# A change to a kernel

A Trainium2 kernel in Tile. Each change is traced through the code before it is run; then its result is given, and at the end why.

## The inputs

From the reference program:

~~~python
D_MODEL = 1024
BATCH = 1
SEQ = 512
DEPTH = 2
D_MIX = D_MODEL
N_MIXERS = 4
G_WIDTH = D_MIX // N_MIXERS
HEAD_DIM = 64
N_GROUP_HEADS = G_WIDTH // HEAD_DIM
D_FF = 2816
RMS_EPS = 1e-6
POOL_WINDOWS = (2, 4, 8, 16)
POOL_CH = G_WIDTH // len(POOL_WINDOWS)
RWKV_HEADS = N_GROUP_HEADS
RWKV_N = HEAD_DIM
RWKV_W_RANK = 64
RWKV_A_RANK = 32
RWKV_G_RANK = 64
RWKV_SIZES = (G_WIDTH, G_WIDTH, G_WIDTH, RWKV_W_RANK, RWKV_A_RANK, RWKV_G_RANK)
RWKV_COLS = sum(RWKV_SIZES)
RWKV_LN_EPS = 64e-5
NSA_HEADS = N_GROUP_HEADS
NSA_CMP_LEN = 32
NSA_CMP_STRIDE = 16
NSA_CMP_HIDDEN = 128
NSA_SEL_BLOCK = 64
NSA_TOP_N = 16
NSA_WINDOW = 512
NSA_QBLK = 64
NSA_FORCE_BONUS = 1e4
NSA_NEG = -1e9
NSA_SIZES = (G_WIDTH,) + (HEAD_DIM,) * 6 + (3 * NSA_HEADS,)
NSA_COLS = sum(NSA_SIZES)
CONV_WIDTH = 3
CONV_COLS = 3 * G_WIDTH
P_SIZES = (G_WIDTH, RWKV_COLS, NSA_COLS, CONV_COLS)
P_TOTAL = sum(P_SIZES)
kernel_name = "hybrid_parallel_heads_block"
~~~

The reference program's inputs, by name, type and shape:

~~~text
x: float32 [1, 512, 1024]
ffn1_norm: float32 [2, 1024]
ffn1_w_gate: float32 [2, 1024, 2816]
ffn1_w_up: float32 [2, 1024, 2816]
ffn1_w_down: float32 [2, 2816, 1024]
mix_norm: float32 [2, 1024]
w_in: float32 [2, 1024, 2604]
pool_w: float32 [2, 4, 64, 64]
pool_scale: float32 [2, 256]
rwkv_mu: float32 [2, 928]
rwkv_w0: float32 [2, 256]
rwkv_w_up: float32 [2, 64, 256]
rwkv_a0: float32 [2, 256]
rwkv_a_up: float32 [2, 32, 256]
rwkv_g_up: float32 [2, 64, 256]
rwkv_k_k: float32 [2, 256]
rwkv_k_a: float32 [2, 256]
rwkv_r_k: float32 [2, 4, 64]
rwkv_ln_w: float32 [2, 256]
rwkv_ln_b: float32 [2, 256]
nsa_q_norm: float32 [2, 64]
nsa_k_norm: float32 [2, 3, 64]
nsa_cmp_pos: float32 [2, 32, 64]
nsa_cmp_k_w1: float32 [2, 2048, 128]
nsa_cmp_k_w2: float32 [2, 128, 64]
nsa_cmp_v_w1: float32 [2, 2048, 128]
nsa_cmp_v_w2: float32 [2, 128, 64]
conv_w: float32 [2, 3, 256]
w_out: float32 [2, 1024, 1024]
ffn2_norm: float32 [2, 1024]
ffn2_w_gate: float32 [2, 1024, 2816]
ffn2_w_up: float32 [2, 1024, 2816]
ffn2_w_down: float32 [2, 2816, 1024]
~~~

## The kernel

This version passes the check below. Parts that the changes do not touch are left out, as marked.

~~~python
import math
from contextlib import ExitStack
import numpy as np
import concourse.bass as bass
import concourse.tile as tile
from concourse import mybir
from concourse._compat import with_exitstack
F32 = mybir.dt.float32
F32R = mybir.dt.float32r
I32 = mybir.dt.int32
AF = mybir.ActivationFunctionType
ALU = mybir.AluOpType
AX = mybir.AxisListType
PSUM = bass.MemoryType.PSUM
P = 128
DEPTH = 2
D = 1024
S = 512
FF = 2816
NF = FF // P
NFH = NF // 2
NCH = D // P
HD = 64
C = 64
NC = S // C
NEG = -1e9
RMS_EPS = 1e-6
LN_EPS = 64e-5
DECAY = math.exp(-0.5)
GELU_A = 0.044715
GELU_B = math.sqrt(2.0 / math.pi)
NAMES = ["L0", "L1", "k0", "r0", "v0", "k1", "r1", "v1", "q0", "q1", "KS", "VS", "KV",
         "a0", "a1", "c0", "u0", "b0", "c1", "u1", "b1"]
NT = len(NAMES)
def _layout(entries):
    off, pos = {}, 0
    for name, width in entries:
        off[name] = (pos, width)
        pos += width
    return off, pos
CST, NCST = _layout([
    ("ident", 128), ("bd", 128), ("ind", 6 * 32), ("bias", 512), ("cbias", 512), ("rv", 16),
    ("msk", 128), ("off1", 64), ("rmask", 512), ("pfix", 32), ("pinv", 2), ("sc", 1), ("ones", 1), ("slq", 2), ("sl", 16),
])
VEC, NVEC = _layout([
    ("g1", 8), ("gm", 8), ("g2", 8), ("mu", 8), ("w0", 2), ("a0", 2), ("kk", 2), ("ka", 2), ("rk", 2),
    ("lnw", 2), ("lnb", 2), ("qw", 1), ("kw", 1), ("kc", 1), ("conv", 6), ("ps", 2), ("pos", 16),
])
MAT, NMAT = _layout([("wg", 256), ("aup", 256), ("pw", 256), ("w2k", 128), ("w2v", 64)])
def _constants():
    c = np.zeros((P, NCST), np.float32)
    def put(name, a):
        o, w = CST[name]
        c[:, o:o + w] = np.asarray(a, np.float32).reshape(P, w)
    p = np.arange(P)
    put("ident", np.eye(P))
    put("bd", (p[:, None] // 64) == (p[None] // 64))
    ind = np.zeros((P, 6, 32))
    for i in range(6):
        ind[p, i, 2 * i + p // 64] = 1.0
    put("ind", ind)
    slopes = 2.0 ** (-8.0 * np.arange(1, 5) / 4)
    rel = np.arange(512)[None] - 384 - p[:, None]
    put("bias", np.where(rel <= 0, rel, NEG * 256))
    t = 128 * np.arange(4)[None] + p[:, None]
    n = np.arange(32)
    dist = t[:, :, None, None] - (16 * n + 31)[None, None, None]
    ok = (dist >= 0) & (n < 31)
    put("cbias", np.where(ok, -dist + 0 * slopes[None, None, :, None], NEG * 256))
    rv = np.ones((P, 4, 4))
    rv[:31, 0] = 0.0
    put("rv", rv)
    s = p % 64
    put("msk", np.concatenate([s[:, None] < np.arange(64)[None], s[:, None] <= np.arange(64)[None]], 1))
    tb = np.arange(64) // 16
    sb = s // 16
    put("off1", (sb[:, None] % 2 == 0) & (tb[None] == sb[:, None] + 1))
    put("rmask", np.broadcast_to((np.arange(512) % 64 != 0)[None], (P, 512)))
    win = np.stack([np.where(p < 64, 2, 4), np.where(p < 64, 8, 16)], 1)
    tt = np.arange(16)
    put("pfix", 1.0 / np.minimum(tt[None, None] + 1, win[:, :, None]))
    put("pinv", 1.0 / win)
    put("sc", np.where(p < 64, 1.0, 0.5))
    put("ones", np.ones((P, 1)))
    put("slq", np.stack([np.where(p < 64, 0.125 / slopes[2 * j], 0.125 / slopes[2 * j + 1]) for j in range(2)], 1))
    put("sl", np.broadcast_to(np.tile(slopes, 4)[None], (P, 16)))
    return c
class Net:
    def __init__(self, ctx, tc):
        self.ctx, self.tc, self.nc = ctx, tc, tc.nc
        pool = lambda name, bufs, **kw: ctx.enter_context(tc.tile_pool(name=name, bufs=bufs, **kw))
        self.cst = pool("cst", 1)
        self.vp = pool("vp", 2)
        self.hp = pool("hp", 1)
        self.wst = pool("wst", 2)
        self.wsp = pool("wsp", 2)
        self.sm = pool("sm", 2)
        self.tp = pool("tp", 6)
        self.ps = pool("ps", 1, space=PSUM)
        self.dr = pool("dr", 1, space=bass.MemoryType.DRAM)
        self.n = 0
    def nm(self, s):
        self.n += 1
        return f"{s}_{self.n}"
    def psum(self, tag, bufs):
        return self.ps.tile([P, 512], F32, tag=tag, name=self.nm(tag), bufs=bufs)
    def pd(self):
        return self.psum("d", 2)
    def pr(self):
        return self.psum("r", 2)
    def pn(self):
        return self.psum("n", 2)
    def tmp(self):
        return self.tp.tile([P, 528], F32, tag="t", name=self.nm("t"))
    def small(self, n, tag, dt=F32, bufs=2):
        return self.sm.tile([P, n], dt, tag=tag, name=self.nm(tag), bufs=bufs)
    def constants(self, cst):
        t = self.cst.tile([P, NCST], F32, tag="cst", name="cst")
        self.nc.sync.dma_start(t, cst)
        self.c = {k: t[:, o:o + w] for k, (o, w) in CST.items()}
        self.ident = self.c["ident"]
# ... lines 122 to 124 left out
        for g in range(2):
            self.adram.append(self.dr.tile([64, 1040], F32, tag=f"a{g}", name=f"adram{g}"))
            t = self.dr.tile([2, 64, 1040], F32, tag=f"t{g}", name=f"tdram{g}")
            for k in range(2):
                for q in range(4):
                    self.nc.sync.dma_start(t[k, 16 * q:16 * q + 16].rearrange("b (s w) -> (b s) w", w=130),
                                           zero[:, 0:130])
            self.tdram.append(t)
        self.ind = self.c["ind"].rearrange("p (a b) -> p a b", b=32)
    def vectors(self, vec, mat):
        nc = self.nc
        v = self.vp.tile([P, NVEC], F32, tag="vec", name=self.nm("vec"))
        nc.sync.dma_start(v, vec)
        m = self.vp.tile([P, NMAT], F32, tag="mat", name=self.nm("mat"), bufs=1)
        nc.sync.dma_start(m, mat)
        d = self.vp.tile([P, 24], F32, tag="der", name=self.nm("der"))
        self.v = {k: v[:, o:o + w] for k, (o, w) in VEC.items()}
        self.m = {k: m[:, o:o + w] for k, (o, w) in MAT.items()}
        self.om = d[:, 0:8]
        nc.vector.tensor_scalar(self.om, self.v["mu"], -1.0, 1.0, ALU.mult, ALU.add)
        self.hw0 = d[:, 8:10]
        nc.vector.tensor_scalar(self.hw0, self.v["w0"], 0.5, None, ALU.mult)
        self.ha0 = d[:, 10:12]
        nc.vector.tensor_scalar(self.ha0, self.v["a0"], 0.5, None, ALU.mult)
        self.hka = d[:, 12:14]
        nc.vector.tensor_scalar(self.hka, self.v["ka"], 0.5, None, ALU.mult)
        self.oka = d[:, 14:16]
        nc.vector.tensor_scalar(self.oka, self.v["ka"], -0.5, 1.0, ALU.mult, ALU.add)
        self.q8 = d[:, 16:18]
        nc.vector.tensor_scalar(self.q8, self.c["slq"], self.v["qw"], None, ALU.mult)
    def rsqrt(self, v, y, shape):
        nc = self.nc
        n = int(np.prod(shape[1:]))
        i = self.small(n, f"ri{n}", I32)
        h = self.small(n, f"rh{n}")
        u = self.small(n, f"ru{n}")
        nc.vector.tensor_scalar(i, v.bitcast(I32), 1, None, ALU.logical_shift_right)
        nc.vector.tensor_scalar(y.bitcast(I32), i, -1, 0x5F3759DF, ALU.mult, ALU.add)
        nc.vector.tensor_scalar(h, v, -0.5, None, ALU.mult)
        for _ in range(3):
            nc.vector.tensor_mul(u, y, y)
            nc.vector.tensor_mul(u, u, h)
            nc.vector.scalar_tensor_tensor(y, u, 1.5, y, ALU.add, ALU.mult)
    def wload(self, src, n):
        w = self.wst.tile([P, 2048], F32, tag="w", name=self.nm("w"))
        self.nc.sync.dma_start(w[:, :n], src)
        return w
    def split(self, w, n):
        hi = self.wsp.tile([P, 1024], F32R, tag="wh", name=self.nm("wh"))
        lo = self.wsp.tile([P, 1024], F32R, tag="wl", name=self.nm("wl"))
        self.nc.scalar.copy(hi[:, :n], w)
        self.nc.vector.tensor_sub(lo[:, :n], w, hi[:, :n].bitcast(F32))
        return hi, lo
    def mm3(self, ps, wh, wl, xh, xl, n, first=True, last=True):
        for k in range(n):
            sl = slice(k * P, (k + 1) * P)
            self.nc.tensor.matmul(ps, wh[:, sl], xh[:, k], start=(first and k == 0), stop=False)
            self.nc.tensor.matmul(ps, wh[:, sl], xl[:, k], start=False, stop=False)
            self.nc.tensor.matmul(ps, wl[:, sl], xh[:, k], start=False, stop=(last and k == n - 1))
    def sumsq(self, c):
        nc = self.nc
        if c == 0:
            nc.scalar.activation(self.sq, self.x[:, 0], AF.Square)
            return
        t = self.tmp()[:, :S]
        nc.scalar.activation(t, self.x[:, c], AF.Square)
        nc.vector.tensor_add(self.sq, self.sq, t)
    def norm(self, g):
        nc = self.nc
        st = self.pd()
        for i in range(4):
            nc.tensor.matmul(st[:, i:i + 1], self.sq[:, i * P:(i + 1) * P], self.c["ones"],
                             start=True, stop=True)
        v = self.small(4, "nv")
        nc.vector.tensor_scalar(v, st[:, 0:4], 1.0 / D, RMS_EPS, ALU.mult, ALU.add)
        y = self.small(4, "ny")
        self.rsqrt(v, y, [P, 4])
        bc = self.pd()
        for i in range(4):
            nc.tensor.transpose(bc[:, i * P:(i + 1) * P], y[:, i:i + 1].to_broadcast([P, P]), self.ident)
        hh = self.hp.tile([P, NCH, S], F32R, tag="hh", name=self.nm("hh"))
        hl = self.hp.tile([P, NCH, S], F32R, tag="hl", name=self.nm("hl"))
        for c in range(NCH):
            t = self.tmp()[:, :S]
            nc.vector.scalar_tensor_tensor(t, self.x[:, c], g[:, c:c + 1], bc, ALU.mult, ALU.mult)
            nc.scalar.copy(hh[:, c], t)
            nc.vector.tensor_sub(hl[:, c], t, hh[:, c].bitcast(F32))
        return hh, hl
    def ffn(self, g, wgu, wd, last=False):
        nc = self.nc
        hh, hl = self.norm(g)
        wgu = wgu.rearrange("p f a -> p (f a)")
        with self.tc.tile_pool(name=self.nm("ap"), bufs=1) as ap:
            for half in range(2):
                ah = ap.tile([P, NFH, S], F32R, tag="ah", name=self.nm("ah"))
                al = ap.tile([P, NFH, S], F32R, tag="al", name=self.nm("al"))
                for f in range(NFH):
                    ff = half * NFH + f
                    w = self.wload(wgu[:, ff * 2048:(ff + 1) * 2048], 2048)
                    pg, pu = self.pd(), self.pr()
                    for ps, o in ((pg, 0), (pu, 1024)):
                        wh, wl = self.split(w[:, o:o + 1024], 1024)
                        self.mm3(ps, wh, wl, hh, hl, NCH)
                    th = self.tmp()[:, :S]
                    nc.scalar.activation(th, pg, AF.Tanh, scale=0.5)
                    nc.vector.scalar_tensor_tensor(th, th, 1.0, pg, ALU.add, ALU.mult)
                    a = self.tmp()[:, :S]
                    nc.vector.tensor_mul(a, th, pu)
                    nc.scalar.copy(ah[:, f], a)
                    nc.vector.tensor_sub(al[:, f], a, ah[:, f].bitcast(F32))
                for d in range(NCH):
                    w = self.wload(wd[:, half, d], NFH * P)
                    ps = self.pd() if d % 2 == 0 else self.pn()
                    for a, b in ((0, 6), (6, NFH)):
                        wh, wl = self.split(w[:, a * P:b * P], (b - a) * P)
                        self.mm3(ps, wh, wl, ah[:, a:b], al[:, a:b], b - a, a == 0, b == NFH)
                    nc.vector.scalar_tensor_tensor(self.x[:, d], ps, 0.25, self.x[:, d], ALU.mult, ALU.add)
                    if half == 1:
                        if last:
                            nc.sync.dma_start(self.out[d * P:(d + 1) * P], self.x[:, d])
                        else:
                            self.sumsq(d)
    def mix(self, win, wout, cmpk, cmpv):
        nc = self.nc
        hh, hl = self.norm(self.v["gm"])
        nc.gpsimd.dma_start(self.xd, self.x)
        self.xes.close()
        win = win.rearrange("p t a -> p (t a)")
        state = {"w": None}
        def tilep(i):
            if i % 2 == 0:
                n = min(2, NT - i) * 1024
                state["w"] = self.wload(win[:, i * 1024:i * 1024 + n], n)
            ps = self.pd()
            o = (i % 2) * 1024
            wh, wl = self.split(state["w"][:, o:o + 1024], 1024)
            self.mm3(ps, wh, wl, hh, hl, NCH)
            return ps
        with ExitStack() as es:
            self.mp = es.enter_context(self.tc.tile_pool(name=self.nm("mp"), bufs=1))
            self.mixers(tilep, cmpk, cmpv)
        self.open_x()
        for d in range(NCH):
            nc.gpsimd.dma_start(self.x[:, d], self.xd[:, d])
        for d in range(NCH):
            if d % 2 == 0:
                w = self.wload(wout[:, d:d + 2].rearrange("p d a -> p (d a)"), 2048)
            o = (d % 2) * 1024
            wh, wl = self.split(w[:, o:o + 1024], 1024)
            ps = self.pd() if d % 2 == 0 else self.pn()
            self.mm3(ps, wh, wl, self.yh, self.yl, NCH)
            nc.vector.tensor_add(self.x[:, d], self.x[:, d], ps)
            self.sumsq(d)
    def open_x(self):
        self.xes = ExitStack()
        xp = self.xes.enter_context(self.tc.tile_pool(name=self.nm("xp"), bufs=1))
        self.sq = xp.tile([P, S], F32, tag="sq", name=self.nm("sq"))
        self.x = xp.tile([P, NCH, S], F32, tag="x", name=self.nm("x"))
    def mt(self, name, shape, dt=F32, bufs=None):
        kw = {} if bufs is None else {"bufs": bufs}
        return self.mp.tile(shape, dt, tag=name, name=self.nm(name), **kw)
    def yt(self, c):
        t = self.mt(f"y{c}", [P, S])
        self.y[c] = t
        return t
    def mixers(self, tilep, cmpk, cmpv):
        nc = self.nc
        self.y = {}
        sh = {}
        for i in range(8):
            ps = tilep(i)
            sh[NAMES[i]] = self.shift(ps, i)
        rw = Rwkv(self, sh)
        for j in range(2):
            rw.prep(j)
        rw.half(0)
        raw = {}
        for i in range(8, 13):
            ps = tilep(i)
            t = self.ring() if NAMES[i] in ("VS", "KV") else self.mt(NAMES[i], [P, S])
            nc.scalar.copy(t, ps)
            raw[NAMES[i]] = t
        units = self.nsa(raw, sh["L1"], cmpk, cmpv)
        rw.half(1)
        for j in range(2):
            self.pool(j, tilep(13 + j))
        for j in range(2):
            self.conv(j, tilep, 15 + 3 * j)
        self.yh = self.hp.tile([P, NCH, S], F32R, tag="hh", name=self.nm("yh"))
        self.yl = self.hp.tile([P, NCH, S], F32R, tag="hl", name=self.nm("yl"))
        for c in (0, 1, 6, 7):
            self.put(c, slice(0, S), self.y[c])
        for g in range(2):
            for _ in rw.chain(g):
                for _ in range(3):
                    next(units, None)
            rw.out(g)
        for _ in units:
            pass
    def put(self, c, sl, src):
        self.nc.scalar.copy(self.yh[:, c, sl], src)
        self.nc.vector.tensor_sub(self.yl[:, c, sl], src, self.yh[:, c, sl].bitcast(F32))
    def ring(self):
        return self.mt("s", [P, S], bufs=4)
    def uring(self):
        return self.mt("u", [P, 16 + S], bufs=4)
    def shift(self, ps, i):
        nc = self.nc
        name = NAMES[i]
        m = self.tmp()
        nc.gpsimd.memset(m[:, 0:1], 0.0)
        nc.scalar.activation(m[:, 1:S + 1], ps, AF.Copy, scale=self.v["mu"][:, i:i + 1])
        if name[0] == "L":
            t = self.mt(name, [P, S])
        else:
            self.rkv = self.mt("rkv", [P, C + S], bufs=5)
            t = self.rkv[:, C:]
            if name == "v0":
                self.v0 = self.rkv
                nc.gpsimd.memset(self.v0[:, 0:C], 0.0)
        nc.vector.scalar_tensor_tensor(t, ps, self.om[:, i:i + 1], m[:, 0:S], ALU.mult, ALU.add)
        return t
    def headnorm(self, sqs, rows, eps, psum):
        nc = self.nc
        pst = psum()
        for i, (sq, k) in enumerate(sqs):
            nc.tensor.matmul(pst[0:32], self.ind[:, k], sq, start=(i == 0), stop=(i == len(sqs) - 1))
        st = self.tmp()[0:32, :S]
        nc.scalar.copy(st, pst[0:32])
        pt = psum()
        for i in range(4):
            nc.tensor.transpose(pt[:, i * 32:(i + 1) * 32], st[:, i * P:(i + 1) * P], self.ident[0:32, 0:32])
        v = self.small(4 * rows, f"hv{rows}")
        y = self.small(4 * rows, f"hy{rows}")
        src = pt[:, 0:128].rearrange("p (i r) -> p i r", r=32)[:, :, 0:rows]
        v3 = v.rearrange("p (i r) -> p i r", r=rows)
        if eps is None:
            nc.vector.tensor_scalar(v3, src, 1e-24, None, ALU.max)
        else:
            nc.vector.tensor_scalar(v3, src, 1.0 / HD, eps, ALU.mult, ALU.add)
        self.rsqrt(v, y, [P, 4 * rows])
        out = []
        for _, k in sqs:
            b = psum()
            for i in range(4):
                o = rows * i + 2 * k
                w = self.mt("bc", [P, 2, HD])
                nc.gpsimd.tensor_copy(w, y[:, o:o + 2].unsqueeze(2).to_broadcast([P, 2, HD]))
                nc.tensor.transpose(b[:, i * P:(i + 1) * P], w.rearrange("p a b -> p (a b)"), self.ident)
            out.append(b)
        return out
    def nsa(self, raw, L1, cmpk, cmpv):
        nc = self.nc
        v, c = self.v, self.c
        Q = [raw["q0"], raw["q1"]]
        KS, VS, KV = raw["KS"], raw["VS"], raw["KV"]
        VT = self.mt("VT", [P, 4, P])
        pv = self.pn()
        for i in range(4):
            nc.tensor.transpose(pv[:, i * P:(i + 1) * P], VS[:, i * P:(i + 1) * P], self.ident)
        nc.scalar.copy(VT.rearrange("p a b -> p (a b)"), pv)
        self.blocks = self.cmp_blocks(KV)
        sqs = []
        for k, t in enumerate(Q + [KS]):
            sq = self.ring()
            nc.scalar.activation(sq, t, AF.Square)
            sqs.append((sq, k))
        pst = self.pn()
        for i, (sq, k) in enumerate(sqs):
            nc.tensor.matmul(pst[0:32], self.ind[:, k], sq, start=(i == 0), stop=(i == 2))
        st = self.ring()[0:32, :S]
# ... lines 396 to 413 left out
        KW = self.mt("KW", [P, S])
# ... lines 415 to 417 left out
        pg = self.pn()
# ... lines 419 to 435 left out
            nc.vector.tensor_tensor_reduce(sc[:, :w], pq[:, :w], c["bias"][:, S - w:S],
                                           -(2.0 ** (-2 * (h + 1))), 3.0e38, ALU.add, ALU.min, mx)
# ... lines 438 to 464 left out
        def run():
            prev = None
            for u in units:
                sc = scores(*u)
                if prev is not None:
                    values(*prev)
                prev = (sc, *u)
                yield
            values(*prev)
# ... lines 474 to 494 left out
    def compress(self, Q, cmpk, cmpv, gh):
# ... lines 496 to 498 left out
        for which, src in ((0, cmpk), (1, cmpv)):
# ... lines 500 to 516 left out
            nc.vector.tensor_mul(u, u, x)
            pt = self.pn()
            nc.tensor.transpose(pt[:, 0:32], u, self.ident[0:32, 0:32])
            hT = self.mt(f"hT{which}", [P, 4, 32])
            for r in range(1 if which == 0 else 4):
                nc.scalar.copy(hT[:, r], pt[:, 0:32])
            hid.append(hT)
        pk = self.pn()
        nc.tensor.matmul(pk[0:32, 0:P], hid[0][:, 0], self.m["w2k"], start=True, stop=True)
        kc = self.mt("kc", [32, P])
        nc.scalar.copy(kc, pk[0:32, 0:P])
        kq = self.mt("kq", [32, P])
        ss = self.small(1, "kss")
        nc.gpsimd.memset(ss, 1.0)
        nc.scalar.activation(kq[:, 0:64], kc[:, 0:64], AF.Square, accum_out=ss[0:32])
        nc.vector.tensor_scalar(ss, ss, 1.0 / HD, RMS_EPS, ALU.mult, ALU.add)
        rs = self.small(1, "krs")
        self.rsqrt(ss, rs, [P, 1])
        nc.vector.tensor_scalar(kc, kc, rs[0:32], None, ALU.mult)
        pt = self.pn()
        nc.tensor.transpose(pt[:, 0:32], kc, self.ident[0:32, 0:32])
        kbd = self.mt("kbd", [P, 2, 32])
        nc.gpsimd.memset(kbd, 0.0)
        for hf in range(2):
            hs = slice(64 * hf, 64 * hf + 64)
            nc.vector.tensor_scalar(kbd[hs, hf], pt[hs, 0:32], v["kc"][hs], None, ALU.mult)
        pv = self.pn()
        nc.tensor.matmul(pv[:, 0:64], hid[1].rearrange("p a b -> p (a b)"), self.m["w2v"], start=True, stop=True)
        vc = self.mt("vc", [P, 2, 2, HD])
        nc.gpsimd.memset(vc, 0.0)
        for h in range(4):
            hs = slice(32 * h, 32 * h + 32)
            nc.scalar.copy(vc[hs, h // 2, h % 2], pv[hs, 0:64])
        pq = self.pn()
        for i in range(4):
            for j in range(2):
                o = (2 * i + j) * 64
                nc.tensor.matmul(pq[:, o:o + 64], Q[j][:, i * P:(i + 1) * P], kbd.rearrange("p a b -> p (a b)"),
                                 start=True, stop=True)
        E = self.mt("PC", [P, 4, 4, 32])
        ef = E.rearrange("p i h n -> p (i h n)")
        e3 = E.rearrange("p i h n -> p (i h) n")
        bc = lambda a: a.unsqueeze(2).to_broadcast([P, 16, 32])
        nc.vector.tensor_add(ef, pq, c["cbias"])
        nc.vector.tensor_mul(e3, e3, bc(c["sl"]))
        mx = self.small(16, "cmx")
        nc.vector.tensor_reduce(mx, e3, AX.X, ALU.max)
        nc.vector.tensor_sub(e3, e3, bc(mx))
        nc.scalar.activation(ef, ef, AF.Exp)
        sm = self.small(16, "csm")
        nc.vector.tensor_reduce(sm, e3, AX.X, ALU.add)
        nc.vector.reciprocal(sm, sm)
        nc.vector.tensor_mul(sm, sm, c["rv"])
        nc.vector.tensor_mul(sm.rearrange("p (i h) -> p i h", h=4), sm.rearrange("p (i h) -> p i h", h=4), gh[:, :, :, 0])
        nc.vector.tensor_mul(e3, e3, bc(sm))
        return E, vc
    def conv(self, j, tilep, i):
        nc = self.nc
        cw = self.v["conv"]
        pc = tilep(i)
        ct = self.uring()[:, :S]
        nc.scalar.copy(ct, pc)
        pu = tilep(i + 1)
        z = self.uring()[:, :S + 2]
        nc.gpsimd.memset(z[:, 0:2], 0.0)
        nc.vector.tensor_mul(z[:, 2:], ct, pu)
        t = self.yt(6 + j)
        nc.scalar.activation(t, z[:, 0:S], AF.Copy, scale=cw[:, j:j + 1])
        for w in (1, 2):
            nc.vector.scalar_tensor_tensor(t, z[:, w:w + S], cw[:, 2 * w + j:2 * w + j + 1], t, ALU.mult, ALU.add)
        pb = tilep(i + 2)
        nc.vector.tensor_mul(t, t, pb)
    def pool(self, j, pa):
        nc = self.nc
        u = self.uring()
        nc.gpsimd.memset(u[:, 0:16], 0.0)
        nc.scalar.copy(u[:, 16:], pa)
        a = self.uring()
        b = self.uring()
        add = nc.gpsimd.tensor_add
        add(a[:, 1:], u[:, 1:], u[:, :-1])
        nc.gpsimd.memset(a[:, 0:1], 0.0)
        if j == 1:
            nc.gpsimd.memset(b[:, 0:2], 0.0)
            add(b[:, 2:], a[:, 2:], a[:, :-2])
            nc.gpsimd.memset(a[:, 0:4], 0.0)
            add(a[:, 4:], b[:, 4:], b[:, :-4])
        sh = 2 if j == 0 else 8
# ... lines 605 to 611 left out
        pp = self.pn()
        nc.tensor.matmul(pp, self.m["pw"][:, j * P:(j + 1) * P], tot, start=True, stop=True)
        nc.scalar.activation(self.yt(j), pp, AF.Copy, scale=self.v["ps"][:, j:j + 1])
class Rwkv:
    def __init__(self, net, sh):
        self.net, self.sh = net, sh
        nc = net.nc
        self.T0 = sh["L0"]
        nc.scalar.activation(self.T0, self.T0, AF.Tanh, scale=net.c["sc"])
# ... lines 621 to 629 left out
    def prep(self, j):
        net = self.net
        nc, v, c, sh, sav = net.nc, net.v, net.c, self.sh, self.sav
        js = slice(j * P, (j + 1) * P)
        k, r, vv = sh[f"k{j}"], sh[f"r{j}"], sh[f"v{j}"]
        psw = net.pr()
        nc.tensor.matmul(psw, net.m["wg"][0:64, js], self.T0[0:64], start=True, stop=True)
        lw = net.tmp()[:, :S]
        nc.scalar.activation(lw, psw, AF.Tanh, bias=net.hw0[:, j:j + 1], scale=0.5)
        nc.vector.tensor_scalar(lw, lw, -0.5 * DECAY, -0.5 * DECAY, ALU.mult, ALU.add)
        psa = net.pr()
        nc.tensor.matmul(psa, net.m["aup"][0:32, js], sh["L1"][0:32], start=True, stop=True)
        tha = net.tmp()[:, :S]
        nc.scalar.activation(tha, psa, AF.Tanh, bias=net.ha0[:, j:j + 1], scale=0.5)
        cs = net.tmp()[:, :S]
        nc.vector.tensor_tensor_scan(cs, c["rmask"], lw, 0.0, ALU.mult, ALU.add)
        E = net.tmp()[:, :NC * (C + 1)].rearrange("p (a b) -> p a b", b=C + 1)
        nc.gpsimd.memset(E[:, :, 0:1], 1.0)
        nc.scalar.activation(E[:, :, 1:], cs.rearrange("p (a b) -> p a b", b=C), AF.Exp)
        Em = net.tmp()[:, :S].rearrange("p (a b) -> p a b", b=C)
        nc.scalar.activation(Em, cs.rearrange("p (a b) -> p a b", b=C), AF.Exp, scale=-1.0)
        w = net.mt(f"W{j}", [P, NC])
        nc.gpsimd.tensor_copy(w, E[:, :, C])
        self.W.append(w)
        sq = net.tmp()[:, :S]
        nc.scalar.activation(sq, k, AF.Square, scale=v["kk"][:, j:j + 1])
        rb = net.headnorm([(sq, 0)], 2, None, net.pr)[0]
        kk = net.tmp()[:, :S]
        nc.vector.scalar_tensor_tensor(kk, k, v["kk"][:, j:j + 1], rb, ALU.mult, ALU.mult)
        kr = net.mt(f"KR{j}", [P, NC, 2, C])
        r3 = lambda a: a.rearrange("p (a b) -> p a b", b=C)
        nc.vector.tensor_mul(kr[:, :, 0], r3(kk), E[:, :, 0:C])
        nc.vector.tensor_mul(kr[:, :, 1], r3(r), E[:, :, 1:])
        ak = net.mt(f"AK{j}", [P, NC, 2, C])
        nc.vector.scalar_tensor_tensor(kk, tha, 1.0, kk, ALU.add, ALU.mult)
        nc.vector.scalar_tensor_tensor(ak[:, :, j], r3(kk), -0.5, Em, ALU.mult, ALU.mult)
        nc.vector.tensor_scalar(tha, tha, net.hka[:, j:j + 1], net.oka[:, j:j + 1], ALU.mult, ALU.add)
        nc.vector.tensor_mul(tha, tha, k)
        nc.vector.tensor_mul(ak[:, :, 1 - j], r3(tha), Em)
        nc.vector.scalar_tensor_tensor(tha, tha, v["rk"][:, j:j + 1], r, ALU.mult, ALU.mult)
        for g in range(2):
            pv = net.pr()
            for cc in range(4):
                ch = 4 * g + cc
                if j == 0:
                    nc.tensor.transpose(pv[:, cc * P:(cc + 1) * P], net.v0[:, ch * C:(ch + 2) * C], net.ident)
                else:
                    nc.tensor.transpose(pv[0:64, cc * P:(cc + 1) * P], vv[:, ch * C:(ch + 1) * C], net.ident)
            hs = slice(64 * (1 - j), 64 * (2 - j))
            nc.scalar.copy(sav[hs, 4 * g:4 * g + 4, j].rearrange("p a b d -> p a (b d)"),
                           pv[hs].rearrange("p (a b) -> p a b", b=P))
        pb = net.pr()
        nc.tensor.matmul(pb, c["bd"], tha, start=True, stop=True)
        nc.vector.tensor_mul(vv, vv, pb)
        self.bv.append(vv)
        self.KR.append(kr)
        self.AK.append(ak)
    def chain(self, g):
        net = self.net
        nc, sav, KR, W = net.nc, self.sav, self.KR, self.W
        M, T64 = self.M[g], self.T64[g]
        for cc in range(4):
            ch = 4 * g + cc
            H = self.Hb[ch % 5]
# ... lines 694 to 702 left out
            R = net.mt("R", [P, P], bufs=2)
# ... lines 704 to 733 left out
    def out(self, g):
        net = self.net
        nc, v, sav, KR = net.nc, net.v, self.sav, self.KR
        M = self.M[g]
        py = []
        for j in range(2):
            p = net.pr()[:, 0:256]
            p4 = p.rearrange("p (c h v) -> p c h v", c=2, h=2)
            for cc in range(4):
                ch = 4 * g + cc
                H = self.Hb[ch % 5]
# ... lines 745 to 765 left out
        pg = net.pr()
# ... lines 767 to 773 left out
        net = self.net
        nc = net.nc
        bc = lambda a: a.unsqueeze(2).to_broadcast([P, 4, HD])
        y = net.tmp()[:, :S].rearrange("p (j c h v) -> p j c h v", j=2, c=2, h=2)
        yf = y.rearrange("p j c h v -> p j (c h) v")
        mu = net.small(8, "lmu")
# ... lines 780 to 794 left out
    def half(self, g):
        net = self.net
        nc, c, KR, AK, W = net.nc, net.c, self.KR, self.AK, self.W
        M = net.mt("M", [P, 2, 2, 4, 2, C], bufs=2)
# ... lines 799 to 810 left out
        tmp = net.tmp()[0:64]
# ... lines 812 to 821 left out
        T = Tb[:, 0]
# ... lines 823 to 828 left out
        TP = net.mt("T16", [P, 2, 4, C])
        TT = net.mt("TT", [P, 2, 4, C], bufs=2)
# ... lines 831 to 840 left out
        NO = net.tmp()[:, :S].rearrange("p (h c t) -> p h c t", h=2, c=4)
# ... lines 842 to 848 left out
        pu = net.pr()
        for j, cc, hp in insts:
# ... lines 851 to 853 left out
        U = net.tmp()[:, :S].rearrange("p (h c t) -> p h c t", h=2, c=4)
        nc.scalar.copy(f(U), pu)
        pt = net.pr()
        for j, cc, hp in insts:
# ... lines 858 to 861 left out
        for j, cc, hp in insts:
# ... lines 863 to 866 left out
        for j in range(2):
            a = slice(64 * j, 64 * j + 32)
            nc.vector.tensor_add(T32[a].rearrange("p h c t -> p (h c) t"),
                                 p2[a, 0:256].rearrange("p (i t) -> p i t", t=32),
                                 T16[a, :, :, 0:32].rearrange("p h c t -> p (h c) t"))
        nc.vector.tensor_add(f(TT), f(TT), pt)
        p3 = net.pr()
        for j, cc, hp in insts:
            a, b = slice(64 * j, 64 * j + 32), slice(64 * j + 32, 64 * j + 64)
            o = (hp * 4 + cc) * 32
            nc.tensor.matmul(p3[b, o:o + 32], M[a, j, hp, cc, 0, 32:64], T32[a, hp, cc], start=True, stop=True)
        for j in range(2):
            b = slice(64 * j + 32, 64 * j + 64)
            nc.scalar.copy(T32[b].rearrange("p h c t -> p (h c t)"), p3[b, 0:256])
        p4 = net.pr()
        for j, cc, hp in insts:
            a, b = slice(64 * j, 64 * j + 32), slice(64 * j + 32, 64 * j + 64)
            o = (hp * 4 + cc) * 32
            nc.tensor.matmul(p4[a, o:o + 32], T32[b, hp, cc], TT[b, hp, cc, 32:64], start=True, stop=True)
        for j in range(2):
            a = slice(64 * j, 64 * j + 32)
            nc.vector.tensor_copy(TT[a, :, :, 32:64].rearrange("p h c t -> p (h c) t"),
                                  p4[a, 0:256].rearrange("p (i t) -> p i t", t=32))
        for j in range(2):
            ake = net.tmp()[:, :S].rearrange("p (a b) -> p a b", b=P)
            akv = AK[j][:, 4 * g:4 * g + 4].rearrange("p c a b -> p c (a b)")
            nc.vector.tensor_mul(ake, akv, W[j][:, 4 * g:4 * g + 4].unsqueeze(2).to_broadcast([P, 4, P]))
            pk = net.pr()
            for cc in range(4):
                nc.tensor.transpose(pk[:, cc * P:(cc + 1) * P], ake[:, cc], net.ident)
            nc.scalar.copy(akv, pk.rearrange("p (c a) -> p c a", c=4))
        self.M[g], self.T64[g] = M, TT
@with_exitstack
def tile_hybrid_trunk(ctx, tc, x, cst, vec, mat, win, wout, g1, d1, g2, d2, cmpk, cmpv, out):
    nc = tc.nc
    net = Net(ctx, tc)
    net.constants(cst)
    net.open_x()
    net.xd = net.dr.tile([P, NCH, S], F32, tag="xd", name="xd")
    net.out = out
    for c in range(NCH):
        nc.sync.dma_start(net.x[:, c], x[c * P:(c + 1) * P])
        net.sumsq(c)
    for l in range(DEPTH):
        net.vectors(vec[l], mat[l])
        net.ffn(net.v["g1"], g1[l], d1[l])
        net.mix(win[l], wout[l], cmpk[l], cmpv[l])
        net.ffn(net.v["g2"], g2[l], d2[l], last=(l == DEPTH - 1))
    net.xes.close()
def _arrange(i):
    L = DEPTH
    f = lambda n: np.asarray(i[n])
    def chan(a):
        return a.reshape(L, -1, P).transpose(0, 2, 1)
    W = f("w_in")
    A, B = 0, 256
    N = B + 928
    V = N + 652
    z = np.zeros((L, D, 84), np.float32)
    cols = {
        "L0": [(B + 768, 64), (B + 864, 64)], "L1": [(B + 832, 32), (N + 640, 12), z],
        "r0": [(B, 128)], "r1": [(B + 128, 128)], "k0": [(B + 256, 128)], "k1": [(B + 384, 128)],
        "v0": [(B + 512, 128)], "v1": [(B + 640, 128)],
        "q0": [(N, 128)], "q1": [(N + 128, 128)], "KV": [(N + 256, 128)],
        "KS": [(N + 384, 64), (N + 512, 64)], "VS": [(N + 448, 64), (N + 576, 64)],
        "u0": [(V, 128)], "u1": [(V + 128, 128)], "b0": [(V + 256, 128)], "b1": [(V + 384, 128)],
        "c0": [(V + 512, 128)], "c1": [(V + 640, 128)], "a0": [(A, 128)], "a1": [(A + 128, 128)],
    }
    parts = []
    for n in NAMES:
        for e in cols[n]:
            parts.append(W[:, :, e[0]:e[0] + e[1]] if isinstance(e, tuple) else e)
    win = np.concatenate(parts, 2).reshape(L, NCH, P, NT, P).transpose(0, 2, 3, 1, 4).reshape(L, P, NT, D)
    wout = f("w_out").reshape(L, NCH, P, NCH, P).transpose(0, 2, 3, 1, 4).reshape(L, P, NCH, D)
    def gu(n):
        a = np.stack([f(f"{n}_w_gate"), f(f"{n}_w_up")], 1)
        return a.reshape(L, 2, NCH, P, NF, P).transpose(0, 3, 4, 1, 2, 5).reshape(L, P, NF, 2 * D)
    def dn(n):
        a = f(f"{n}_w_down").reshape(L, 2, NFH, P, NCH, P)
        return a.transpose(0, 3, 1, 4, 2, 5).reshape(L, P, 2, NCH, NFH * P)
    mu = f("rwkv_mu")
    pad = np.zeros((L, 96), np.float32)
    mus = np.concatenate([mu[:, 768:832], mu[:, 864:928], mu[:, 832:864], pad, mu[:, 256:384], mu[:, 0:128],
                          mu[:, 512:640], mu[:, 384:512], mu[:, 128:256], mu[:, 640:768]], 1)
    kn = f("nsa_k_norm")
    vecs = [chan(f("ffn1_norm")), chan(f("mix_norm")), chan(f("ffn2_norm")), chan(mus), chan(f("rwkv_w0")),
            chan(f("rwkv_a0")), chan(f("rwkv_k_k")), chan(f("rwkv_k_a")), chan(f("rwkv_r_k").reshape(L, 256)),
            chan(f("rwkv_ln_w")), chan(f("rwkv_ln_b")), chan(np.tile(f("nsa_q_norm"), (1, 2))),
            chan(np.concatenate([kn[:, 1], kn[:, 2]], 1)), chan(np.tile(kn[:, 0], (1, 2))),
            chan(f("conv_w").reshape(L, 768)), chan(f("pool_scale")), chan(f("nsa_cmp_pos").reshape(L, 2048))]
    vec = np.concatenate(vecs, 2)
    mat = np.zeros((L, P, NMAT), np.float32)
    def put(name, a, r0=0, c0=0):
        o = MAT[name][0] + c0
        mat[:, r0:r0 + a.shape[1], o:o + a.shape[2]] = a
    put("wg", f("rwkv_w_up"))
    put("wg", f("rwkv_g_up"), 64)
    put("aup", f("rwkv_a_up"))
    pw = f("pool_w")
    for gi in range(4):
        put("pw", pw[:, gi], 64 * (gi % 2), 128 * (gi // 2) + 64 * (gi % 2))
    put("w2k", np.tile(f("nsa_cmp_k_w2"), (1, 1, 2)))
    put("w2v", f("nsa_cmp_v_w2"))
    cw1 = lambda n: f(n).reshape(L, 16, P, P).transpose(0, 2, 1, 3)
    return {
        "x": f("x")[0].T, "cst": _constants(), "vec": vec, "mat": mat, "win": win, "wout": wout,
        "g1": gu("ffn1"), "d1": dn("ffn1"), "g2": gu("ffn2"), "d2": dn("ffn2"),
        "cmpk": cw1("nsa_cmp_k_w1"), "cmpv": cw1("nsa_cmp_v_w1"),
    }
def kernel(**inputs):
# ... lines 977 to 980 left out
    for name, a in _arrange(inputs).items():
        a = np.ascontiguousarray(a)
        arrays[f"in_{name}"] = a
        args.append(nc.dram_tensor(f"in_{name}", a.shape, mybir.dt.from_np(a.dtype), kind="ExternalInput").ap())
    out = nc.dram_tensor("out", (D, S), F32, kind="ExternalOutput").ap()
# ... lines 986 to 990 left out
~~~

## The check

Each version is built for the chip and then run in the instruction-level simulator with its race detector on. The run must end, and the outputs must be finite and agree with the reference within bounds. A version can fail by a data race, a semaphore race, a deadlock, NaN or inf, wrong values, a read of memory that it has not written, or a refusal by the build. The simulator fills memory that was never written with NaN and refuses most reads of bytes that still belong to an earlier tile. Tile gives a tile its slot at its first write; tiles of one tag take their slots in the order in which the code first writes them, while other ready work may be reordered; a deadlock over slots is found when the kernel is built. The race detector takes semaphore waits and drains, with what follows from them, as order. Queue order serves between TensorE's matmuls and transposes, except in the row-tile case below; on another engine it does not order a compute instruction's write after an earlier compute instruction's read, whatever the distance. It also counts as data races, when nothing orders them, two engines on one PSUM bank and 32-partition quadrant, reads included; two matmuls from different row tiles of one tiling mode into one bank and quadrant; and two Pool instructions in which different Q7 cores both read or both write the same 16 partitions, the cores being counted from each operand's start partition. A wait on an engine's compute instruction covers its earlier compute instructions. Most reads of SBUF or PSUM bytes last written under another tensor's name are refused, padding included.

## Change 1, to the kernel above

~~~diff
--- before.py
+++ after.py
@@ -23,6 +23,8 @@
 HD = 64
 C = 64
 NC = S // C
+ALL = slice(0, S)
+HALVES = (slice(0, S // 2), slice(S // 2, S))
 NEG = -1e9
 RMS_EPS = 1e-6
 LN_EPS = 64e-5
@@ -39,7 +41,7 @@
         pos += width
     return off, pos
 CST, NCST = _layout([
-    ("ident", 128), ("bd", 128), ("ind", 6 * 32), ("bias", 512), ("cbias", 512), ("rv", 16),
+    ("ident", 128), ("bd", 128), ("ind", 6 * 32), ("bias", 512), ("cbias", 128), ("rv", 16),
     ("msk", 128), ("off1", 64), ("rmask", 512), ("pfix", 32), ("pinv", 2), ("sc", 1), ("ones", 1), ("slq", 2), ("sl", 16),
 ])
 VEC, NVEC = _layout([
@@ -64,9 +66,9 @@
     put("bias", np.where(rel <= 0, rel, NEG * 256))
     t = 128 * np.arange(4)[None] + p[:, None]
     n = np.arange(32)
-    dist = t[:, :, None, None] - (16 * n + 31)[None, None, None]
+    dist = t[:, :, None] - (16 * n + 31)[None, None]
     ok = (dist >= 0) & (n < 31)
-    put("cbias", np.where(ok, -dist + 0 * slopes[None, None, :, None], NEG * 256))
+    put("cbias", np.where(ok, -dist, NEG * 256))
     rv = np.ones((P, 4, 4))
     rv[:31, 0] = 0.0
     put("rv", rv)
@@ -172,47 +174,48 @@
     def split(self, w, n):
         hi = self.wsp.tile([P, 1024], F32R, tag="wh", name=self.nm("wh"))
         lo = self.wsp.tile([P, 1024], F32R, tag="wl", name=self.nm("wl"))
-        self.nc.scalar.copy(hi[:, :n], w)
-        self.nc.vector.tensor_sub(lo[:, :n], w, hi[:, :n].bitcast(F32))
+        self.cut(hi[:, :n], lo[:, :n], w)
         return hi, lo
+    def cut(self, hi, lo, w):
+        self.nc.scalar.copy(hi, w)
+        self.nc.vector.tensor_sub(lo, w, hi.bitcast(F32))
     def mm3(self, ps, wh, wl, xh, xl, n, first=True, last=True):
         for k in range(n):
             sl = slice(k * P, (k + 1) * P)
             self.nc.tensor.matmul(ps, wh[:, sl], xh[:, k], start=(first and k == 0), stop=False)
             self.nc.tensor.matmul(ps, wh[:, sl], xl[:, k], start=False, stop=False)
             self.nc.tensor.matmul(ps, wl[:, sl], xh[:, k], start=False, stop=(last and k == n - 1))
-    def sumsq(self, c):
+    def sumsq(self, c, sl=ALL):
         nc = self.nc
         if c == 0:
-            nc.scalar.activation(self.sq, self.x[:, 0], AF.Square)
+            nc.scalar.activation(self.sq[:, sl], self.x[:, 0, sl], AF.Square)
             return
-        t = self.tmp()[:, :S]
-        nc.scalar.activation(t, self.x[:, c], AF.Square)
-        nc.vector.tensor_add(self.sq, self.sq, t)
-    def norm(self, g):
-        nc = self.nc
-        st = self.pd()
-        for i in range(4):
-            nc.tensor.matmul(st[:, i:i + 1], self.sq[:, i * P:(i + 1) * P], self.c["ones"],
-                             start=True, stop=True)
-        v = self.small(4, "nv")
-        nc.vector.tensor_scalar(v, st[:, 0:4], 1.0 / D, RMS_EPS, ALU.mult, ALU.add)
-        y = self.small(4, "ny")
-        self.rsqrt(v, y, [P, 4])
-        bc = self.pd()
-        for i in range(4):
+        t = self.tmp()[:, sl]
+        nc.scalar.activation(t, self.x[:, c, sl], AF.Square)
+        nc.vector.tensor_add(self.sq[:, sl], self.sq[:, sl], t)
+    def htiles(self, pool):
+        return [pool.tile([P, NCH, S], F32R, tag=t, name=self.nm(t)) for t in ("hh", "hl")]
+    def norm(self, g, h, hf):
+        nc = self.nc
+        sl = HALVES[hf]
+        st = self.psum("c", 1)
+        for i in range(2):
+            o = hf * 256 + i * P
+            nc.tensor.matmul(st[:, i:i + 1], self.sq[:, o:o + P], self.c["ones"], start=True, stop=True)
+        v = self.small(2, "nv")
+        nc.vector.tensor_scalar(v, st[:, 0:2], 1.0 / D, RMS_EPS, ALU.mult, ALU.add)
+        y = self.small(2, "ny")
+        self.rsqrt(v, y, [P, 2])
+        bc = self.psum("o", 1)[:, 0:256]
+        for i in range(2):
             nc.tensor.transpose(bc[:, i * P:(i + 1) * P], y[:, i:i + 1].to_broadcast([P, P]), self.ident)
-        hh = self.hp.tile([P, NCH, S], F32R, tag="hh", name=self.nm("hh"))
-        hl = self.hp.tile([P, NCH, S], F32R, tag="hl", name=self.nm("hl"))
         for c in range(NCH):
-            t = self.tmp()[:, :S]
-            nc.vector.scalar_tensor_tensor(t, self.x[:, c], g[:, c:c + 1], bc, ALU.mult, ALU.mult)
-            nc.scalar.copy(hh[:, c], t)
-            nc.vector.tensor_sub(hl[:, c], t, hh[:, c].bitcast(F32))
-        return hh, hl
-    def ffn(self, g, wgu, wd, last=False):
-        nc = self.nc
-        hh, hl = self.norm(g)
+            t = self.tmp()[:, 0:256]
+            nc.vector.scalar_tensor_tensor(t, self.x[:, c, sl], g[:, c:c + 1], bc, ALU.mult, ALU.mult)
+            nc.scalar.copy(h[0][:, c, sl], t)
+            nc.vector.tensor_sub(h[1][:, c, sl], t, h[0][:, c, sl].bitcast(F32))
+    def ffn(self, h, wgu, wd, g, spill):
+        nc = self.nc
         wgu = wgu.rearrange("p f a -> p (f a)")
         with self.tc.tile_pool(name=self.nm("ap"), bufs=1) as ap:
             for half in range(2):
@@ -221,10 +224,12 @@
                 for f in range(NFH):
                     ff = half * NFH + f
                     w = self.wload(wgu[:, ff * 2048:(ff + 1) * 2048], 2048)
-                    pg, pu = self.pd(), self.pr()
-                    for ps, o in ((pg, 0), (pu, 1024)):
-                        wh, wl = self.split(w[:, o:o + 1024], 1024)
-                        self.mm3(ps, wh, wl, hh, hl, NCH)
+                    pp = (self.pd(), self.pr())
+                    ws = [self.split(w[:, o:o + 1024], 1024) for o in (0, 1024)]
+                    for sl in HALVES if ff == 0 else (ALL,):
+                        for ps, (wh, wl) in zip(pp, ws):
+                            self.mm3(ps[:, sl], wh, wl, h[0][:, :, sl], h[1][:, :, sl], NCH)
+                    pg, pu = pp
                     th = self.tmp()[:, :S]
                     nc.scalar.activation(th, pg, AF.Tanh, scale=0.5)
                     nc.vector.scalar_tensor_tensor(th, th, 1.0, pg, ALU.add, ALU.mult)
@@ -232,25 +237,44 @@
                     nc.vector.tensor_mul(a, th, pu)
                     nc.scalar.copy(ah[:, f], a)
                     nc.vector.tensor_sub(al[:, f], a, ah[:, f].bitcast(F32))
+                tail = []
                 for d in range(NCH):
                     w = self.wload(wd[:, half, d], NFH * P)
+                    if half == 1 and d >= NCH - 2:
+                        dh = ap.tile([P, NFH * P], F32R, tag=f"dh{d}", name=self.nm("dh"))
+                        dl = ap.tile([P, NFH * P], F32R, tag=f"dl{d}", name=self.nm("dl"))
+                        self.cut(dh, dl, w[:, :NFH * P])
+                        tail.append((d, dh, dl))
+                        continue
                     ps = self.pd() if d % 2 == 0 else self.pn()
                     for a, b in ((0, 6), (6, NFH)):
                         wh, wl = self.split(w[:, a * P:b * P], (b - a) * P)
                         self.mm3(ps, wh, wl, ah[:, a:b], al[:, a:b], b - a, a == 0, b == NFH)
-                    nc.vector.scalar_tensor_tensor(self.x[:, d], ps, 0.25, self.x[:, d], ALU.mult, ALU.add)
-                    if half == 1:
-                        if last:
-                            nc.sync.dma_start(self.out[d * P:(d + 1) * P], self.x[:, d])
-                        else:
-                            self.sumsq(d)
-    def mix(self, win, wout, cmpk, cmpv):
-        nc = self.nc
-        hh, hl = self.norm(self.v["gm"])
-        nc.gpsimd.dma_start(self.xd, self.x)
+                    self.down(ps, d, ALL, half, g, spill)
+                nh = self.htiles(self.hp) if tail and g is not None else None
+                for hf, sl in enumerate(HALVES):
+                    for d, dh, dl in tail:
+                        ps = (self.pd() if d % 2 == 0 else self.pn())[:, 0:256]
+                        self.mm3(ps, dh, dl, ah[:, :, sl], al[:, :, sl], NFH)
+                        self.down(ps, d, sl, half, g, spill)
+                    if nh:
+                        self.norm(g, nh, hf)
+        return nh
+    def down(self, ps, d, sl, half, g, spill):
+        nc = self.nc
+        nc.vector.scalar_tensor_tensor(self.x[:, d, sl], ps, 0.25, self.x[:, d, sl], ALU.mult, ALU.add)
+        if half == 1:
+            if g is None:
+                nc.sync.dma_start(self.out[d * P:(d + 1) * P, sl], self.x[:, d, sl])
+            else:
+                self.sumsq(d, sl)
+            if spill and sl.stop == S:
+                nc.gpsimd.dma_start(self.xd[:, d], self.x[:, d])
+    def mix(self, h, win, wout, cmpk, cmpv, g):
+        nc = self.nc
         self.xes.close()
         win = win.rearrange("p t a -> p (t a)")
-        state = {"w": None}
+        state = {"w": None, "first": []}
         def tilep(i):
             if i % 2 == 0:
                 n = min(2, NT - i) * 1024
@@ -258,23 +282,42 @@
             ps = self.pd()
             o = (i % 2) * 1024
             wh, wl = self.split(state["w"][:, o:o + 1024], 1024)
-            self.mm3(ps, wh, wl, hh, hl, NCH)
+            if i < 2:
+                state["first"].append((ps, wh, wl))
+                if i == 1:
+                    for sl in HALVES:
+                        for ps, wh, wl in state["first"]:
+                            self.mm3(ps[:, sl], wh, wl, h[0][:, :, sl], h[1][:, :, sl], NCH)
+                return ps
+            self.mm3(ps, wh, wl, h[0], h[1], NCH)
             return ps
         with ExitStack() as es:
             self.mp = es.enter_context(self.tc.tile_pool(name=self.nm("mp"), bufs=1))
             self.mixers(tilep, cmpk, cmpv)
         self.open_x()
+        self.hes = ExitStack()
+        hp = self.hes.enter_context(self.tc.tile_pool(name=self.nm("h2"), bufs=1))
+        nh = self.htiles(hp)
         for d in range(NCH):
             nc.gpsimd.dma_start(self.x[:, d], self.xd[:, d])
+        ws = {}
         for d in range(NCH):
             if d % 2 == 0:
                 w = self.wload(wout[:, d:d + 2].rearrange("p d a -> p (d a)"), 2048)
             o = (d % 2) * 1024
-            wh, wl = self.split(w[:, o:o + 1024], 1024)
-            ps = self.pd() if d % 2 == 0 else self.pn()
-            self.mm3(ps, wh, wl, self.yh, self.yl, NCH)
-            nc.vector.tensor_add(self.x[:, d], self.x[:, d], ps)
-            self.sumsq(d)
+            ws[d] = self.split(w[:, o:o + 1024], 1024)
+            if d < NCH - 2:
+                self.wout(d, ws[d], ALL)
+        for hf, sl in enumerate(HALVES):
+            for d in (NCH - 2, NCH - 1):
+                self.wout(d, ws[d], sl)
+            self.norm(g, nh, hf)
+        return nh
+    def wout(self, d, w, sl):
+        ps = (self.pd() if d % 2 == 0 else self.pn())[:, sl]
+        self.mm3(ps, *w, self.yh[:, :, sl], self.yl[:, :, sl], NCH)
+        self.nc.vector.tensor_add(self.x[:, d, sl], self.x[:, d, sl], ps)
+        self.sumsq(d, sl)
     def open_x(self):
         self.xes = ExitStack()
         xp = self.xes.enter_context(self.tc.tile_pool(name=self.nm("xp"), bufs=1))
@@ -557,7 +600,9 @@
         ef = E.rearrange("p i h n -> p (i h n)")
         e3 = E.rearrange("p i h n -> p (i h) n")
         bc = lambda a: a.unsqueeze(2).to_broadcast([P, 16, 32])
-        nc.vector.tensor_add(ef, pq, c["cbias"])
+        for i in range(4):
+            nc.vector.tensor_add(E[:, i], pq[:, P * i:P * i + P].rearrange("p (h n) -> p h n", n=32),
+                                 c["cbias"][:, 32 * i:32 * i + 32].unsqueeze(1).to_broadcast([P, 4, 32]))
         nc.vector.tensor_mul(e3, e3, bc(c["sl"]))
         mx = self.small(16, "cmx")
         nc.vector.tensor_reduce(mx, e3, AX.X, ALU.max)
@@ -907,11 +952,20 @@
     for c in range(NCH):
         nc.sync.dma_start(net.x[:, c], x[c * P:(c + 1) * P])
         net.sumsq(c)
+    net.vectors(vec[0], mat[0])
+    h = net.htiles(net.hp)
+    for hf in range(2):
+        net.norm(net.v["g1"], h, hf)
     for l in range(DEPTH):
-        net.vectors(vec[l], mat[l])
-        net.ffn(net.v["g1"], g1[l], d1[l])
-        net.mix(win[l], wout[l], cmpk[l], cmpv[l])
-        net.ffn(net.v["g2"], g2[l], d2[l], last=(l == DEPTH - 1))
+        h = net.ffn(h, g1[l], d1[l], net.v["gm"], True)
+        h = net.mix(h, win[l], wout[l], cmpk[l], cmpv[l], net.v["g2"])
+        if l + 1 < DEPTH:
+            net.vectors(vec[l + 1], mat[l + 1])
+            h = net.ffn(h, g2[l], d2[l], net.v["g1"], False)
+            net.hes.close()
+        else:
+            net.ffn(h, g2[l], d2[l], None, False)
+    net.hes.close()
     net.xes.close()
 def _arrange(i):
     L = DEPTH
~~~

### Trace

1. Hunks, in the diff's order.
 - `ALL` and `HALVES` are token slices: 0:512, and 0:256 with 256:512.
 - `cbias` shrinks from 512 to 128 columns, in the layout and in `_constants`.
 - `split` now calls `cut`.
 - `sumsq` takes a slice. `norm` works on one half and writes tiles made by `htiles`; its PSUM comes from tags "c" and "o", one buffer each.
 - `ffn` receives `h`, splits ff 0 into halves, keeps d = 6 and 7 of half 1 as resident `dh`/`dl`, and calls the next norm itself. `down` also stores to `xd`.
 - `mix` receives `h`, postpones the matmuls of tiles 0 and 1 in `tilep`, opens a pool "h2", and splits the last two output columns by halves.
 - `compress` adds `cbias` in four broadcast pieces.
 - The driver runs the first norm up front and moves `vectors`.

2. `cbias`. `t[:, :, None] - (16 * n + 31)[None, None]` has shape [128, 4, 32], which reshapes to [128, 128] as `put` demands. At i = 3 the slice is columns 96:128, broadcast over 4 heads against `pq[:, 384:512]` viewed as [128, 4, 32]. The old constant had the same value for all heads because of `0 * slopes`. There is one PSUM input and one SBUF input. The values agree.

3. First norm. `net.vectors(vec[0], mat[0])` precedes it, so `g1` exists. For hf = 1, `o = 256 + i * P` gives 256 and 384. Each `st[:, i:i+1]` is a complete single-matmul group. `bc` is 256 wide and is matched with `self.x[:, c, 256:512]`. Both halves of `hh` and `hl` are written before `ffn` starts. The multiply takes one PSUM input, which fits the PSUM page of the Trainium skill: at most one tensor input of a VectorE instruction may come from PSUM.

4. PSUM banks. Tags "d", "r" and "n" take two banks each, so six; "c" and "o" make eight if nothing else is allocated. Other tags may stand in lines of `scores`, `values` and `chain` that are left out, so whether those two names already exist cannot be read. The printed lines show no excess.

5. `ffn` at ff 0. `pp` is one "d" and one "r" tile. The order is: half 0 into d, half 0 into r, half 1 into d, half 1 into r. Does the `start=True` at columns 256:512 damage the first half? The Trainium skill on PSUM says that `first_mm` clears written bits over the bank but not data. The half-0 group in that bank has already received its last matmul, so its sums stay. At ff 1 and ff 21 the loop runs once with `ALL`.

6. `ffn` tail. In half 1, d = 0 to 5 go through `split`, and d = 6, 7 are cut into `dh`, `dl` of 1408 columns. `mm3(ps, dh, dl, ah[:, :, sl], al[:, :, sl], NFH)` uses k = 0 to 10, whose last weight slice is 1280:1408, inside the tile. For half 0 of the tokens d = 6 and 7 update `x` and `sq`, then `norm(g, nh, 0)` runs. `sq[:, 0:256]` is complete by then, since d = 0 to 5 added all columns. Does `nh` in tag "hh" collide with the old `h`? All reads of `h` lie in the f loops, which come earlier in the code, so the slot can be released.

7. Spill. For d = 0 to 5 `sl.stop == S` holds with `ALL`; for 6 and 7 it holds only on the second half, after both halves of that row are updated. All eight rows reach `xd` before `self.xes.close()`. This closes.

8. SBUF in the second `ffn`, in bytes per partition: hp 32768, h2 32768, ap 2·22528 + 4·5632 = 67584, xp 18432, wst 16384, wsp 16384, tp 12672, mat 3840. That is 200832. The constants now have 1862 columns, 7448 bytes, giving 208280. `vec` and `der` with two buffers add about 800, giving about 209.1 thousand against about 212,800. The "sm" tags cost 64 bytes each or more; together they add about 3.1 thousand. The margin is about 600 bytes, and left-out lines may hold further tags, so the total cannot be completed. The printed terms fit.

9. `tilep` for tile 0. `mixers` is printed in full and no hunk touches it:
 `ps = tilep(i)` then `sh[NAMES[i]] = self.shift(ps, i)`.
 With i = 0 the new `tilep` loads w, takes `ps = self.pd()`, splits the weights, runs `state["first"].append((ps, wh, wl))`, skips the `if i == 1` block, and returns `ps`. No matmul has been issued into that tile. Who then writes it before `shift`?

10. `shift(ps, 0)` begins with a memset of `m[:, 0:1]`, then `nc.scalar.activation(m[:, 1:S + 1], ps, AF.Copy, ...)`, and afterwards `scalar_tensor_tensor(t, ps, ...)`. Both read all 512 columns of the new "d" tile. The first write to this tile comes at i = 1, in `for sl in HALVES: for ps, wh, wl in state["first"]`, which the Python loop reaches only after `shift(ps, 0)` has returned. Could scheduling repair it? Dependencies are recorded in trace order: the matmul becomes a write after the reads, never their producer. The reads therefore see a tile with no writer and no slot yet; the bank can only hold an earlier tile's data.

11. Tile 1 and later. At i = 1 the inner loop rebinds `ps`, ending on the last entry, which is tile 1's own `ps`, so the return value is right. Tile 1 is written in both halves before its `shift`. From i = 2 on, each tile is filled before return. Only L0 is affected, and every path into `mix` passes through it.

12. Output columns. `ws[6]` and `ws[7]` come from the two buffers of "wh" and "wl", and no third split follows before their last use, so that closes. `wout(d, ws[d], sl)` writes columns `sl` of its own PSUM tile, and the norm of half 0 needs `x` and `sq` in 0:256 only. `h2` is opened after xp and closed before it.

13. Driver. `vectors(vec[1], mat[1])` precedes the second `ffn` of layer 0. That `ffn` uses `g1` of the new vectors for its next norm, and `g2` was already consumed in `mix`. The last call passes `None`, so `down` stores each slice and no norm follows.

14. Weighing. The narrow SBUF margin is only a possibility. The L0 read is certain: `tilep(0)` returns a PSUM tile whose first write is traced after its readers. On every schedule `shift` reads bytes that no instruction has written under that tile's name, in the first `mix` of layer 0. The forecast is a refusal of that read as unwritten or foreign data. A build error over the missing slot would be the same fault met earlier.

Verdict before the run: it reads memory that it has not written, or goes out of bounds (chance of passing: 3 in 100).

### Result

The version read memory that it had not written, or went out of bounds.

~~~text
RuntimeError: Attempt to read data for psum tensor d_387_2734 (id: 71) accessed memory that's potentially conflicting with
  - d_326_2351 (line 108, id: 61)
  - d_366_2593 (line 108, id: 67)
~~~

## Trying a fix

Steps 9 and 10 found this: `d_387` is the "d" tile returned by `tilep(0)`, read in `shift` before any matmul into it; `d_326` and `d_366` are earlier "d" tiles. The repair must trace `tilep(1)` before the first `shift`, keeping the postponed half-by-half matmuls.

~~~diff
--- before.py
+++ after.py
@@ -335,6 +335,7 @@
         self.y = {}
         sh = {}
+        first = [tilep(0), tilep(1)]
         for i in range(8):
-            ps = tilep(i)
+            ps = first[i] if i < 2 else tilep(i)
             sh[NAMES[i]] = self.shift(ps, i)
         rw = Rwkv(self, sh)
~~~

Both halves of tiles 0 and 1 are now traced before either `shift`, so every read has its writer. Two "d" tiles live together, exactly the two buffers of that tag; two "wh" and two "wl" tiles likewise, and both tiles share one weight load. Tile 2 waits for `shift(ps, 0)`, which waits for nothing later, so no slot cycle arises. No memory is added. What remains is a fault later in the run, hidden so far. Chance of passing: 87 in 100.

The patched version passed the check.

The pass confirms the cause and the order of the patch; the patched version was not run on a chip. The patch cures the fault: every matmul of tiles 0 and 1 is traced before `shift`, and the half-by-half order stays, so no part of the change is given up.

"must trace `tilep(1)`" is too strong: `tilep(0)` could issue both tiles' matmuls itself. The printed code shows no second place to mend.

## Why change 1 failed

The rule comes from the check above: most reads of SBUF or PSUM bytes last written under another tensor's name are refused. Before the change, `tilep` called `self.mm3(ps, wh, wl, hh, hl, NCH)` before each `return ps`, so `shift` always read a filled tile. By the code a chip would also build L0 from an earlier product (not run).

The trace in hindsight. The forecast was right, by the right cause; steps 9 and 10 decided it.

Step 10's "no slot yet" fits the order of the trace, in which the first write comes after the reads; in the run the read still had an address, at bytes that may belong to two earlier tiles. The rest of that sentence, "the bank can only hold an earlier tile's data", is what the message shows.

Step 8's recount holds: 200832, 1862 columns, 208280. It and step 4 rested partly on left-out lines; the run getting as far as this read settles that the build found SBUF and PSUM space. Step 14's alternative, a build error over the slot, did not occur. The patched version passed, so the check found no second fault behind the first.

To carry over. When a helper that returned a filled tile is changed to defer its writes, check that no caller's read of the tile is traced before them.
